# A change to a kernel

A Trainium2 kernel in raw Bass. Each change is traced through the code before it is run; then its result is given, and at the end why.

## The inputs

From the reference program:

~~~python
D_MODEL = 1024
BATCH = 1
SEQ = 1024
DEPTH = 1
PLE_DIM = 256
EPS = 1e-6
HG_HEADS = 4
HG_DK = 128
HG_DV = 128
HG_WIDTH = HG_HEADS * HG_DK
HG_CHUNK = 64
RET_HEADS = 4
RET_DK = 128
RET_DV = 256
RET_QK_WIDTH = RET_HEADS * RET_DK
RET_V_WIDTH = RET_HEADS * RET_DV
RET_CHUNK = 128
ROPE_BASE = 10000.0
IN_SPLITS = [HG_WIDTH, HG_WIDTH, HG_WIDTH, HG_WIDTH,
             RET_QK_WIDTH, RET_QK_WIDTH, RET_V_WIDTH, RET_V_WIDTH,
             D_MODEL, D_MODEL]
IN_TOTAL = sum(IN_SPLITS)
N_GROUPS = 4
EXPERTS_PER_GROUP = 8
N_EXPERTS = N_GROUPS * EXPERTS_PER_GROUP
TOP_K_IN_GROUP = 2
D_EXPERT = 256
kernel_name = 'hybrid_hgrn2_retention_hmoe_block'
_drawn_inputs = setup_inputs
def setup_inputs(seed: int = 0) -> dict:
    key = jax.random.key(seed)
    ks = jax.random.split(key, 24)
    f32 = jnp.float32
    def nrm(k, shape, fan):
        return jax.random.normal(k, shape, f32) * (fan ** -0.5)
    def gain(k, shape):
        return 1.0 + 0.02 * jax.random.normal(k, shape, f32)
    return {
        'x': jax.random.normal(ks[0], (BATCH, SEQ, D_MODEL), f32),
        'p': jax.random.normal(ks[1], (DEPTH, BATCH, SEQ, PLE_DIM), f32),
        'mix_norm': gain(ks[2], (DEPTH, D_MODEL)),
        'w_in': nrm(ks[3], (DEPTH, D_MODEL, IN_TOTAL), D_MODEL),
        'hg_lb_logits': 0.5 * jax.random.normal(ks[4], (DEPTH + 1, HG_WIDTH), f32),
        'hg_norm': gain(ks[5], (DEPTH, HG_DV)),
        'ret_norm': gain(ks[6], (DEPTH, RET_DV)),
        'w_branch_a': nrm(ks[7], (DEPTH, HG_WIDTH, D_MODEL), HG_WIDTH),
        'w_branch_b': nrm(ks[8], (DEPTH, RET_V_WIDTH, D_MODEL), RET_V_WIDTH),
        'w_out': nrm(ks[9], (DEPTH, D_MODEL, D_MODEL), D_MODEL),
        'ffn_norm': gain(ks[10], (DEPTH, D_MODEL)),
        'w_router_group': nrm(ks[11], (DEPTH, D_MODEL, N_GROUPS), D_MODEL),
        'b_router_group': 0.01 * jax.random.normal(ks[12], (DEPTH, N_GROUPS), f32),
        'w_router_expert': nrm(ks[13], (DEPTH, D_MODEL, N_EXPERTS), D_MODEL),
        'b_router_expert': 0.01 * jax.random.normal(ks[14], (DEPTH, N_EXPERTS), f32),
        'w_expert_gate': nrm(ks[15], (DEPTH, N_EXPERTS, D_MODEL, D_EXPERT), D_MODEL),
        'w_expert_up': nrm(ks[16], (DEPTH, N_EXPERTS, D_MODEL, D_EXPERT), D_MODEL),
        'w_expert_down': nrm(ks[17], (DEPTH, N_EXPERTS, D_EXPERT, D_MODEL), D_EXPERT),
        'ple_norm': gain(ks[18], (DEPTH, D_MODEL)),
        'w_ple_gate': nrm(ks[19], (DEPTH, D_MODEL, D_MODEL), D_MODEL),
        'w_ple_proj': nrm(ks[20], (DEPTH, PLE_DIM, D_MODEL), PLE_DIM),
        'final_norm': gain(ks[21], (D_MODEL,)),
    }
def setup_inputs(seed=0):
    import zlib
    import numpy as np
    out = dict(_drawn_inputs(seed))
    spreads = {}
    factors = {'hg_norm': 10.97,
     'ret_norm': 11.892,
     'b_router_group': 6.343,
     'b_router_expert': 14.468,
     'ple_norm': 64.0,
     'final_norm': 7.563,
     'ffn_norm': 3.167}
    for name, (base, spread) in spreads.items():
        noise = np.random.default_rng([zlib.crc32(name.encode()), seed]).standard_normal(out[name].shape)
        drawn = base * np.exp(spread * noise) if base else spread * noise
        out[name] = __import__('jax').numpy.asarray(drawn.astype(out[name].dtype))
    for name, factor in factors.items():
        out[name] = (out[name] * factor).astype(out[name].dtype)
    return out
~~~

## The kernel

This version passes the check below. Parts that the changes do not touch are left out, as marked.

~~~python
from contextlib import ExitStack
import numpy as np
import concourse.bass as bass
import concourse.mybir as mybir
F32 = mybir.dt.float32
F32R = mybir.dt.float32r
F16 = mybir.dt.float16
I32 = mybir.dt.int32
ALU = mybir.AluOpType
ACT = mybir.ActivationFunctionType
AX = mybir.AxisListType
P = 128
S = 1024
D = 1024
KT = D // P
TT = S // P
HALF = 512
EPS = 1e-6
HG_HEADS, HG_DK, HG_DV = 4, 128, 128
HG_CHUNK = 64
HG_NC = S // HG_CHUNK
RET_HEADS, RET_DK, RET_DV = 4, 128, 256
HG_W = HG_HEADS * HG_DV
RET_QK = RET_HEADS * RET_DK
RET_V = RET_HEADS * RET_DV
VW = HG_W + RET_V
HEADS = HG_HEADS + RET_HEADS
HQ, HF, HI, HGATE = 0, HG_W, 2 * HG_W, 3 * HG_W
RQ = 4 * HG_W
RK = RQ + RET_QK
RV = RK + RET_QK
# ... lines 32 to 46 left out
CHUNKS = 3 * EXPERTS
# ... lines 48 to 51 left out
LEAD = 4
# ... lines 53 to 56 left out
    def __init__(self, eng, sem, base=0):
        self.eng, self.sem, self.base, self.n = eng, sem, base, 0
# ... lines 59 to 62 left out
    def wait(self, n=None):
# ... lines 64 to 100 left out
    def sem(self, name):
        self.sems.append(self.nc.alloc_semaphore(f"{self.stage}_{name}"))
        return self.sems[-1]
# ... lines 104 to 107 left out
    for k, (sh, sl, mh, ml) in enumerate(parts):
        nc.tensor.matmul(out, sh, mh, start=(k == 0), stop=False)
        nc.tensor.matmul(out, sh, ml, start=False, stop=False)
        mm = nc.tensor.matmul(out, sl, mh, start=False, stop=(k == n - 1))
    return mm
class Ring:
    def __init__(self, nc, m, kt, w, used, per=1, name="w", slots=None, asked=None, split=None):
        self.nc = nc
        self.raw, self.hi, self.lo = slots or Ring.slots(m, kt, w, name)
        self.asked = asked is not None
        self.loaded = asked or [m.sem(f"{name}_loaded{u}") for u in range(2)]
        self.hi_ok, self.lo_ok = split or (m.sem(name + "_hi_ok"), m.sem(name + "_lo_ok"))
        self.used, self.per = used, per
    @staticmethod
    def slots(m, kt, w, name, raw=None):
# ... lines 123 to 128 left out
    def load(self, sp, i, u, src, kt=KT):
# ... lines 130 to 133 left out
        sp.dma_start(self.raw[:, u, 0:kt], src).then_inc(self.loaded[u], 16)
# ... lines 135 to 139 left out
    def split_lo(self, dve, i, u, kt=KT):
        dve.wait_ge(self.hi_ok, 2 * i + u + 1)
# ... lines 142 to 158 stand in the diff
        gain = m.sb("gain", [P, KT])
        ones, diag = m.sb("ones", [P, P]), m.sb("diag", [P, 2, P])
        stat = m.sb("stat", [P, 4, TT])
        spread = kept["sums"][:].rearrange("p u a b -> p (u a) b")
        sums = m.ps("sums", [P, 4, W])
        x_in = [m.sem(f"x_in{t}") for t in range(TT)]
        first_in = [m.sem(f"first_in{n}") for n in range(QUARTERS)]
        xT_in = {t: m.sem(f"xT_in{t}") for t in range(AHEAD_T, TT)}
        w_in = [m.sem(f"w_in{k}") for k in range(KT)]
        gain_in, ident_in, ones_ok, warmed = m.sem("gain_in"), m.sem("ident_in"), m.sem("ones_ok"), m.sem("warmed")
        warm = m.sb("warm", [P, 1])
        summed, mean_ok, rooted, rstd_ok = m.sem("summed"), m.sem("mean_ok"), m.sem("rooted"), m.sem("rstd_ok")
        plain_hi_ok, plain_lo_ok = m.sem("plain_hi_ok"), m.sem("plain_lo_ok")
        diag_ok, spread_ok, scaled = m.sem("diag_ok"), m.sem("spread_ok"), m.sem("scaled")
# ... lines 173 to 178 stand in the diff
        plain_hi = [ring_hi[:, 0], ring_hi[:, 1], flat(w_hi[:, 1, 0:2, :])]
# ... lines 180 to 193 stand in the diff
            return 2 * SCALED.index(t) + half + 1
# ... lines 195 to 205 stand in the diff
            xT_rows = dram["x_t"].rearrange("(k p) s -> p k s", p=P)
            def load_x(t):
                sp.dma_start(x(t), dram["x"][t * P:(t + 1) * P, :]).then_inc(x_in[t], 16)
            def load_first(n):
                cols = slice(0, AHEAD_T * P)
                sp.dma_start(raw[:, quarter(n), cols], xT_rows[:, quarter(n), cols]).then_inc(first_in[n], 16)
            def load_xT(t):
# ... lines 213 to 223 stand in the diff
            load_step(1)
            load_step(2)
# ... lines 226 to 242 left out
            load_x(2)
# ... lines 244 to 266 stand in the diff
            def plain_high(t, k):
                act.wait_ge(first_in[k // KQ], 16)
                nc.scalar.activation(plain_hi[t][:, k, :], of_tile(raw, t, k), ACT.Copy,
                                     scale=gain[:, k:k + 1]).then_inc(plain_hi_ok, 1)
            def root_of(t):
                act.wait_ge(x_in[t], 16)
                if row_of(t) > 1:
                    act.wait_ge(summed, row_of(t) - 1)
                nc.scalar.activation(ring_raw[:, 0].rearrange("p k c -> p (k c)"), x(t), ACT.Square,
                                     accum_out=stat[:, 0, t:t + 1]).then_inc(summed, 1)
                act.wait_ge(mean_ok, row_of(t))
                nc.scalar.activation(stat[:, 2, t:t + 1], stat[:, 1, t:t + 1], ACT.Sqrt).then_inc(rooted, 1)
            def high(t):
                for half in range(2):
# ... lines 281 to 291 stand in the diff
                nc.scalar.copy(out, src).then_inc(stored[0], 1)
            act.wait_ge(warmed, 1)
            nc.scalar.activation(warm[:], warm[:], ACT.Sqrt).then_inc(warmed, 1)
            step(0)
# ... lines 296 to 298 left out
            for k in range(1, KT):
                step(k)
                for t in range(AHEAD_T):
                    plain_high(t, k)
                if k == KT - 2:
                    root_of(3)
# ... lines 305 to 347 stand in the diff
                                ALU.subtract).then_inc(w_lo_ok, 1)
            def plain_low(t, k):
                dve.wait_ge(plain_hi_ok, plain_at(t, k))
                V.scalar_tensor_tensor(out=plain_lo[t][:, k, :], in0=of_tile(raw, t, k), scalar=gain[:, k:k + 1],
                                       in1=plain_hi[t][:, k, :].bitcast(F32), op0=ALU.mult,
                                       op1=ALU.subtract).then_inc(plain_lo_ok, 1)
            def rstd(t):
                dve.wait_ge(summed, row_of(t))
                V.tensor_scalar(stat[:, 1, t:t + 1], stat[:, 0, t:t + 1], 1.0 / D, EPS,
                                ALU.mult, ALU.add).then_inc(mean_ok, 1)
                dve.wait_ge(rooted, row_of(t))
                V.reciprocal(stat[:, 3, t:t + 1], stat[:, 2, t:t + 1]).then_inc(rstd_ok, 1)
            def diagonal(t):
                j = SCALED.index(t)
                dve.wait_ge(rstd_ok, row_of(t))
                if j == 0:
                    dve.wait_ge(ident_in, 16)
                if j >= 2:
                    dve.wait_ge(spread_ok, j - 1)
                V.tensor_scalar(diag[:, j % 2, :], ident[:], stat[:, 3, t:t + 1], None, ALU.mult).then_inc(diag_ok, 1)
            def scale(t):
# ... lines 369 to 372 left out
                for k in range(KT):
# ... lines 374 to 376 left out
                    if k % 4 == 3:
                        mm.then_inc(scaled, 1)
            def low(t):
                for half in range(2):
                    dve.wait_ge(hT_hi_ok, scaled_at(t, half))
# ... lines 382 to 392 stand in the diff
                V.tensor_copy(out, src).then_inc(stored[1], 1)
            V.memset(ones[:], 1.0).then_inc(ones_ok, 1)
            V.memset(warm[:], 1.0).then_inc(warmed, 1)
            step(0)
# ... lines 397 to 399 left out
            for k in range(1, KT):
# ... lines 401 to 403 left out
                if k == KT - 2:
                    rstd(3)
                    diagonal(3)
            rstd(0)
            scale(3)
            low(3)
# ... lines 410 to 416 stand in the diff
            diagonal(5)
            rstd(2)
            scale(5)
# ... lines 420 to 458 stand in the diff
                pe.wait_ge(ones_ok, 1)
                for _ in range(10):
                    nc.tensor.matmul(spread[:, 3, 0:P], ones[:], ones[:], start=True, stop=True)
            def spread_rstd(t):
                j = SCALED.index(t)
                pe.wait_ge(diag_ok, j + 1)
# ... lines 465 to 477 stand in the diff
                if k == KT - 1:
                    mm.then_inc(full, 1)
            def first_tiles():
                for k in range(KT):
                    pe.wait_ge(w_lo_ok, w_at(0, k))
                    for t in range(AHEAD_T):
# ... lines 484 to 505 stand in the diff
    return [w_in[:, :, c:c + P] for c in cols]
def project_block(nc, pe, ring, kept, i, u, sums, per_done, halves=(0, 1)):
    pe.wait_ge(ring.lo_ok, 2 * i + u + 1)
    for half in halves:
        cols = slice(half * HALF, (half + 1) * HALF)
        mm = three_passes(nc, sums[:, half, :],
                          [(ring.hi[:, u, k, :], ring.lo[:, u, k, :], kept["hT_hi"][:, k, cols],
                            kept["hT_lo"][:, k, cols]) for k in range(KT)])
    if 1 in halves:
        mm.then_inc(per_done, 1)
def hgrn_heads(nc, dram, kept):
# ... lines 517 to 519 left out
    with Memory(nc, "hgrn") as m:
        raw, swapped, copied, swap_ok = kept["raw"], kept["swapped"], kept["copied"], kept["swap_ok"]
# ... lines 522 to 532 left out
        sums = kept["sums"]
# ... lines 534 to 542 left out
        ring = Ring(nc, m, KT, P, projected, slots=kept["weight_slots"], asked=kept["asked"]["hgrn"],
                    split=kept["hgrn_split"])
        values, ident = kept["values"], kept["ident"]
        w_in = dram["w_in"].rearrange("(k p) c -> p k c", p=P)
# ... lines 547 to 563 left out
        def halves(t, h):
            v = t.rearrange("p (n two h) -> p n two h", two=2, h=h)
# ... lines 566 to 572 stand in the diff
                ring.load(sp, i, 0, w_in[:, :, HF + i * HG_DK:HF + (i + 1) * HG_DK])
                ring.load(sp, i, 1, w_in[:, :, HQ + i * HG_DK:HQ + (i + 1) * HG_DK])
            ring.load(sp, HG_HEADS, 0, w_in[:, :, RK:RK + RET_DK])
            ring.load(sp, HG_HEADS, 1, w_in[:, :, RQ:RQ + RET_DK])
# ... lines 577 to 579 left out
        def _(act):
# ... lines 581 to 611 left out
            for i in range(HG_HEADS):
# ... lines 613 to 629 left out
                for half in range(2):
                    act.wait_ge(out_ok, 2 * i + half + 1)
                    nc.scalar.copy(values[:, 4 * half:4 * half + 4, i * HG_DV:(i + 1) * HG_DV],
# ... lines 633 to 639 stand in the diff
            dve.wait_ge(consts, 32)
            nc.vector.tensor_tensor(lb[:, 0, :], logits[:, 0, :], logits[:, 1, :], ALU.subtract).then_inc(bound_d, 1)
# ... lines 642 to 693 left out
            def retention_lo(u):
                dve.wait_ge(kept["reten_split"][0], u + 1)
                nc.vector.tensor_tensor(ring.lo[:, u], ring.raw[:, u], ring.hi[:, u].bitcast(F32),
                                        ALU.subtract).then_inc(kept["reten_split"][1], 1)
# ... lines 698 to 721 left out
        def _(pe):
            def piece(i, u, n, steps=(0, 1, 2, 3)):
# ... lines 724 to 729 stand in the diff
                        pe.wait_ge(q_ok, i)
                    if i >= 2 and u == 0:
                        pe.wait_ge(out_stored, 2 * (i - 1))
                cols = slice(half * HALF, (half + 1) * HALF)
                out = sums[:, 1 - u, half, :]
                for k in [4 * part + step for step in steps]:
                    wh, wl = ring.hi[:, u, k, :], ring.lo[:, u, k, :]
# ... lines 737 to 780 left out
            def output(i, half):
# ... lines 782 to 790 left out
                for c in range(8 * half, 8 * half + 8):
                    nc.tensor.matmul(out(c)[1], chunk(Q[:, i % 2], c), state[:, c, :], start=(c % 8 < 2), stop=False,
                                     skip_group_check=True)
# ... lines 794 to 832 left out
def retention_heads(nc, dram, kept):
    NC = TT
    with Memory(nc, "reten") as m:
        SUMS = TT // RET_HEADS
        sq = m.sb("sq", [P, 2, HALF])
        mean, root, rstd = m.sb("mean", [P, TT, HEADS - 1]), m.sb("root", [P, TT, HEADS - 1]), kept["rstd"]
        raw, swapped, copied, swap_ok = kept["raw"], kept["swapped"], kept["copied"], kept["swap_ok"]
# ... lines 840 to 849 left out
        sums = kept["sums"]
# ... lines 851 to 865 left out
        ring = Ring(nc, m, KT, P, projected, slots=kept["weight_slots"], asked=kept["asked"]["reten"],
                    split=kept["reten_split"])
        values, ident = kept["values"], kept["ident"]
        w_in = dram["w_in"].rearrange("(k p) c -> p k c", p=P)
# ... lines 870 to 874 left out
        def parts_of(i):
            parts = [(values[:, t, 0:HG_W], mean[:, t, 0:HG_HEADS], HG_DV) for t in range(SUMS * i, SUMS * i + SUMS)]
            if i:
                col = HG_W + (i - 1) * RET_DV
# ... lines 879 to 980 left out
        def _(dve):
# ... lines 982 to 994 left out
            def head(i):
# ... lines 996 to 1039 left out
                B11, B12, B21, B22 = ([kept[name][:, 4 * k + i, r * HALF:(r + 1) * HALF].bitcast(F32)
# ... lines 1041 to 1173 left out
def gate_heads(nc, dram, kept):
    NJ = VW // P
    HG_BLOCKS = HG_W // P
    PLAIN, PARTS, SLOTS_W = 4, 7, 4
# ... lines 1178 to 1180 left out
        values, y_hi, y_lo, ident = kept["values"], kept["y_hi"], kept["y_lo"], kept["ident"]
        hT_hi, hT_lo = kept["hT_hi"], kept["hT_lo"]
# ... lines 1183 to 1189 left out
        S1 = board.at("S1", 204, [P, KT // 2, P])
# ... lines 1191 to 1195 left out
        sums = kept["sums"]
# ... lines 1197 to 1204 left out
        w_sums, w_hi_ok, w_lo_ok = m.sem("w_sums"), m.sem("w_hi_ok"), m.sem("w_lo_ok")
# ... lines 1206 to 1210 left out
        w_in = dram["w_in"].rearrange("(k p) c -> p k c", p=P)
# ... lines 1212 to 1220 left out
        def quarter(t, k_half, row_half):
            return t[:, 4 * k_half:4 * k_half + 4, row_half * HALF:(row_half + 1) * HALF]
# ... lines 1223 to 1247 left out
            def store(p):
                sp.wait_ge(silu_ok, PLAIN + 2 * p + 2)
                sp.dma_start(dram["sigs"][p - GATED], staged).then_inc(sig_out, 16)
# ... lines 1251 to 1491 left out
            def product(p, i):
                g = PARTS * p + i
                pe.wait_ge(w_lo_ok, g + 1)
                if i < 2:
                    pe.wait_ge(silu_ok, PLAIN - 1 + 2 * p + i)
                if p == 0 and i in (1, 2, 3, 6):
                    pe.wait_ge(T_in[{1: 2, 2: 1, 3: 3, 6: 4}[i]], 32)
                if i in (4, 5):
                    pe.wait_ge(held, 2 * p + i - 3)
                if i == 6:
                    pe.wait_ge(combined, 5 * p + 2)
                wh, wl = slot(ring.hi, g), slot(ring.lo, g)
                mh, ml = moving(i)
                for k in range(KT // 2):
                    nc.tensor.matmul(bank(i), wh[:, k], mh[:, k], start=(i < 4 and k == 0), stop=False, skip_group_check=True)
                    nc.tensor.matmul(bank(i), wh[:, k], ml[:, k], start=False, stop=False, skip_group_check=True)
                    mm = nc.tensor.matmul(bank(i), wl[:, k], mh[:, k], start=False, stop=(k == KT // 2 - 1),
                                          skip_group_check=True)
                mm.then_inc(used, 1)
# ... lines 1511 to 1533 left out
        self.his = [board.at(f"hi{n}", kib, [P, CHUNK], F32R) for n, kib in enumerate(HI_AT)]
# ... lines 1535 to 1572 left out
def second_part(nc, dram, kept, out):
# ... lines 1574 to 1576 left out
    KD = DE // P
# ... lines 1578 to 1582 left out
        m.sb("room", [P, int(ROOM * 256)])
# ... lines 1584 to 1592 left out
        w_loaded, (w_hi_ok, w_lo_ok) = kept["merge_asked"], kept["merge_split"]
        w_raw, w_hi, w_lo = kept["weight_slots"]
# ... lines 1595 to 1611 left out
        rows = board.at("rows", 80, [P, 2, D])
# ... lines 1613 to 1618 left out
        either, since = board.at("either", 145.8125, [P, T, E], F16), board.at("since", 146.8125, [P, T - 1, E], F16)
# ... lines 1620 to 1649 left out
        summed, mean_ok, rooted, rstd_ok = m.sem("summed"), m.sem("mean_ok"), m.sem("rooted"), m.sem("rstd_ok")
# ... lines 1651 to 1660 left out
        hT_hi, hT_lo = board.at("hT2_hi", 42, [P, 2, KD, P], F32R), board.at("hT2_lo", 44, [P, 2, KD, P], F32R)
# ... lines 1662 to 1667 left out
        hT_hi_ok, hT_lo_ok, y_ok = m.sem("hT_hi_ok"), m.sem("hT_lo_ok"), m.sem("y_ok")
# ... lines 1669 to 1707 left out
        rows_in, stored = [m.sem(f"rows_in{u}") for u in range(2)], [m.sem(f"stored{u}") for u in range(2)]
# ... lines 1709 to 1732 left out
        def products(c, n, half):
            return 4 * c + 2 * n + half + 1
# ... lines 1735 to 1743 left out
        def further(eng, n, before, body, after=None):
# ... lines 1745 to 1787 left out
            V.tensor_tensor(kept["sums"][:, 1, 0], kept["sums"][:, 1, 0], kept["hold"][:, 2], ALU.add).then_inc(last_sum, 1)
# ... lines 1789 to 1963 left out
            def weights():
                dve.wait_ge(exps, 2)
                link(V.reduce_sum(gsum[:], g4s[:], AX.X))
                link(V.reciprocal(gw[:], gsum[:]))
                link(V.tensor_scalar(den[:], p2[:], 1.0, None, ALU.add))
                link(V.reciprocal(inv[:], den[:]))
                link(V.tensor_tensor(weight[:, 0, :], inv[:], gw[:], ALU.mult))
                link(V.tensor_tensor(weight[:, 1, :], weight[:, 0, :], p2[:], ALU.mult))
# ... lines 1972 to 2188 left out
            def load_w(c, n):
                sp.dma_start(part_of(w_raw, c, n), w_ab[n][:, :, c * P:(c + 1) * P]).then_inc(w_loaded[n], 16)
# ... lines 2191 to 2328 left out
            def copy(t, part):
                act.wait_ge(turned_ok[part], t + 1)
                if t >= 2:
                    act.wait_ge(routed, t - 1)
                A.copy(whole[:, t % 2, 4 * part:4 * part + 4, :], banks[:, part, :].rearrange("p (k t) -> p k t", t=P)
                       ).then_inc(copied[part], 1)
# ... lines 2335 to 2365 left out
            def store(e):
                act.wait_ge(chunks.used, chunks.place_of(e, 2) + 1)
                if e >= YS:
                    act.wait_ge(scattered[e % YS], 16 * (e // YS))
                else:
                    act.wait_ge(early_out[e], LOADED + 16)
                for half in range(2):
                    A.copy(y[:, e % YS, half * HALF:(half + 1) * HALF], banks[:, 5 + half, :]).then_inc(y_ok, 1)
# ... lines 2374 to 2929 left out
    dram["rows"] = nc.dram_tensor("rows", [S, D], F32, kind="Internal").ap()
# ... lines 2931 to 2935 left out
        kept = {"ident": top.sb("ident", [P, P])}
        with Memory(nc, "mix") as mix:
            kept["start"] = nc.sbuf_base
            kept["hT_hi"] = mix.sb("hT_hi", [P, KT, S], F32R)
            kept["hT_lo_at"] = nc.sbuf_base
            kept["hT_lo"] = mix.sb("hT_lo", [P, KT, S], F32R)
# ... lines 2942 to 2958 left out
                kept["sums"] = front.ps("sums", [P, 2, 2, HALF])
                with Memory(nc, "heads") as heads:
                    kept["values"] = heads.sb("values", [P, TT, VW])
                    normalised_values(nc, dram, kept)
                    kept["raw"], kept["swapped"] = heads.sb("raw", [P, 2, S]), heads.sb("swapped", [P, 2, S])
# ... lines 2964 to 3005 left out
~~~

## The check

Each version is built for the chip and then run in the instruction-level simulator with its race detector on. The run must end, and the outputs must be finite and agree with the reference within bounds. A version can fail by a data race, a semaphore race, a deadlock, NaN or inf, wrong values, a read of memory that it has not written, or a refusal by the build. The simulator fills memory that was never written with NaN and refuses most reads of bytes that still belong to an earlier tile.

## Change 1, to the kernel above

~~~diff
--- before.py
+++ after.py
@@ -142,17 +142,30 @@
         self.nc.vector.tensor_tensor(self.lo[:, u, 0:kt], self.raw[:, u, 0:kt],
                                      self.hi[:, u, 0:kt].bitcast(F32), ALU.subtract).then_inc(self.lo_ok, 1)
 def normalised_values(nc, dram, kept):
-    W, BLOCKS, QUARTERS = 512, (HI, RV, RV + 512), 4
+    W, QUARTERS = 512, 4
+    HK = KT // 2
     KQ = KT // QUARTERS
     AHEAD_T = 3
     ROWS = (3, 0, 4, 1, 5, 2, 6, 7)
     SCALED = (3, 4, 5, 6, 7, 0, 1, 2)
-    ORDER = {0: tuple(range(TT)), 1: SCALED, 2: SCALED}
+    WEIGHTS = (2, 3, 0, 1)
+    LATE, EARLY_ROWS = slice(S // 2, S), slice(0, S // 2)
+    PARTS = ("T4", "T1", "S1", "S4", "B22", "S2", "T2", "S3", "T3")
+    PRODUCTS = ("A12.B21", "A11.B11", "A22.T4", "S1.T1", "S4.B22", "S2.T2", "S3.T3")
+    FOLLOWED = (2, 3, 0, 1)
+    SUMS = [f"S1 tile {t}" for t in range(3)]
+    SUMS += [f"{name} half {h}" for name in ("T1", "T2", "T4") for h in range(2)]
+    SUMS += [f"S1 tile 3 step {n}" for n in range(3)]
+    SUMS += [f"{name} half {h} step {n}" for name in ("S2", "S4") for n in range(2) for h in range(2)]
+    SUMS += [f"T3 half {h}" for h in range(2)]
+    SUMS += [f"S3 half {h} step {n}" for n in range(3) for h in range(2)]
     with Memory(nc, "vals") as m:
         values, hT_hi, hT_lo, ident = kept["values"], kept["hT_hi"], kept["hT_lo"], kept["ident"]
         ring_raw, ring_hi, ring_lo = kept["weight_slots"]
         raw = nc.alloc_sbuf_tensor_at("vals_xT_raw", [P, KT, S], F32, offset=kept["hT_lo_at"])
+        hi_start = nc.sbuf_base
         w_hi = m.sb("w_hi", [P, 2, KT, W], F32R)
+        w_plain = nc.alloc_sbuf_tensor_at("vals_w_plain", [P, 2, KT, W], F32, offset=hi_start)
         start = nc.sbuf_base
         w_raw = m.sb("w_raw", [P, 2, KT, W])
         w_lo = nc.alloc_sbuf_tensor_at("vals_w_lo", [P, 2, KT, W], F32R, offset=start)
@@ -173,6 +186,11 @@
         hT_hi_ok, hT_lo_ok = m.sem("hT_hi_ok"), m.sem("hT_lo_ok")
         w_hi_ok, w_lo_ok, full = m.sem("w_hi_ok"), m.sem("w_lo_ok"), m.sem("full")
         stored = [m.sem("stored_act"), m.sem("stored_dve")]
+        copies_in = {name: m.sem(f"{name}_in") for name in ("B11", "B21", "B12", "B22")}
+        sum_ok, part_hi_ok, part_lo_ok = m.sem("sum_ok"), m.sem("part_hi_ok"), m.sem("part_lo_ok")
+        ring_start = kept["hT_lo_at"] + KT * S * 4
+        s1_hi, b12, b22_raw = (nc.alloc_sbuf_tensor_at(f"vals_{name}", [P, HK, W], dt, offset=ring_start + n * HK * W * 4)
+                               for n, (name, dt) in enumerate((("s1_hi", F32R), ("b12", F32), ("b22", F32))))
         block = kept["block"]
         def flat(a):
             return a.rearrange("p k c -> p (k c)").rearrange("p (k c) -> p k c", c=P)
@@ -180,14 +198,63 @@
         plain_lo = [ring_lo[:, 0], ring_lo[:, 1], flat(w_hi[:, 1, 2:4, :])]
         def x(t):
             return values[:, t, HG_W:VW]
+        def split_of(tensor, slot):
+            return tensor[:, slot, 0:HK, :], tensor[:, slot, HK:KT, :]
+        def ring_area(tensor):
+            return tensor.rearrange("p u k c -> p (u k c)").rearrange("p (k c) -> p k c", c=W)
+        hi_a, hi_b = split_of(w_hi, 0)
+        lo_a, lo_b = split_of(w_lo, 0)
+        b11_hi, b21_hi = split_of(w_hi, 1)
+        b11_lo, b21_lo = split_of(w_lo, 1)
+        b22_lo = ring_area(ring_lo[:])
+        s2_raw, t2_raw, s3_raw = split_of(w_raw, 1)[0], split_of(w_raw, 0)[0], split_of(w_plain, 1)[1]
+        def pair_of(area, h):
+            return area[:, 2 * h:2 * h + 2, :]
+        def in_rows(t):
+            return x(t).rearrange("p (k c) -> p k c", c=W)
+        rows_of = {"B11": (3, 0), "B21": (1, 2)}
+        s1_raw = values[:, HK:KT, HG_W + W:VW]
+        raws = {"T4": [in_rows(t) for t in rows_of["B21"]], "T1": [in_rows(t) for t in rows_of["B11"]],
+                "S1": [pair_of(s1_raw, h) for h in range(2)], "S4": [pair_of(s1_raw, h) for h in range(2)],
+                "B22": [pair_of(b22_raw, h) for h in range(2)],
+                "S2": [pair_of(s2_raw, h) for h in range(2)],
+                "T2": [pair_of(t2_raw, h) for h in range(2)],
+                "S3": [pair_of(s3_raw, h) for h in range(2)],
+                "T3": [pair_of(b12, h) for h in range(2)]}
+        his = {"T4": hi_a, "T1": lo_b, "S1": s1_hi[:], "S4": b11_hi, "B22": hi_b, "S2": b21_lo, "T2": lo_b,
+               "S3": b11_hi, "T3": hi_a}
+        los = {"T4": hi_b, "T1": b21_hi, "S1": b21_lo, "S4": hi_a, "B22": b22_lo, "S2": b11_lo, "T2": lo_a,
+               "S3": b21_hi, "T3": hi_b}
+        LEFT, RIGHT = slice(0, HK), slice(HK, KT)
+        plain = {"A11": (LEFT, LATE), "A12": (RIGHT, LATE), "A21": (LEFT, EARLY_ROWS), "A22": (RIGHT, EARLY_ROWS)}
+        def operand(name):
+            if name in plain:
+                return hT_hi[:, plain[name][0], plain[name][1]], hT_lo[:, plain[name][0], plain[name][1]]
+            if name == "B11":
+                return b11_hi, b11_lo
+            if name == "B21":
+                return b21_hi, b21_lo
+            return his[name], los[name]
+        def half_of_plain(tensor, name, h):
+            ks, rows = plain[name]
+            return tensor[:, ks.start + 2 * h:ks.start + 2 * h + 2, rows].bitcast(F32)
+        def sum_at(name):
+            return SUMS.index(name) + 1
+        def part_at(name, h):
+            return 2 * PARTS.index(name) + h + 1
+        def done_at(product, place=3):
+            return TT + 4 * PRODUCTS.index(product) + place + 1
+        def out_of(name, j):
+            row, col = {"C11": (HK, 0), "C12": (HK, W), "C21": (0, 0), "C22": (0, W)}[name]
+            return values[:, row + j, HG_W + col:HG_W + col + W]
+        def chain(j):
+            return spread[:, j, :]
         def quarter(n):
             return slice(n * KQ, (n + 1) * KQ)
         def half_of(half):
             return slice(4 * half, 4 * half + 4)
         def of_tile(tile, t, ks):
             return tile[:, ks, t * P:(t + 1) * P]
-        def group(b, t):
-            return b * TT + ORDER[b].index(t)
         def row_of(t):
             return ROWS.index(t) + 1
         def scaled_at(t, half):
@@ -195,11 +262,12 @@
         def plain_at(t, k):
             return AHEAD_T * k + t + 1
         def w_at(b, n):
-            return n + 1 if b == 0 else KT + QUARTERS * (b - 1) + n + 1
+            return n + 1 if b == 0 else KT + WEIGHTS.index(n) + 1
         def store_before(eng, g):
             if g >= 4:
                 eng.wait_ge(stored[g % 2], (g - 4) // 2 + 1)
-        kept["vals_full"] = full
+        kept["vals_full"], kept["vals_done"] = full, done_at("S3.T3")
+        kept["vals_stored"] = stored[1]
         @block.sync
         def _(sp):
             w_rows = dram["w_in"].rearrange("(k p) c -> p k c", p=P)
@@ -213,11 +281,20 @@
                 cols = slice(t * P, (t + 1) * P)
                 sp.dma_start(raw[:, :, cols], xT_rows[:, :, cols]).then_inc(xT_in[t], 16)
             def load_step(k):
-                sp.dma_start(w_raw[:, 0, k, :], w_rows[:, k, BLOCKS[0]:BLOCKS[0] + W]).then_inc(w_in[k], 16)
-            def load_w(b, n):
-                sp.wait_ge(w_hi_ok, w_at(b - 1, n))
-                src = w_rows[:, quarter(n), BLOCKS[b]:BLOCKS[b] + W]
-                sp.dma_start(w_raw[:, b % 2, quarter(n), :], src).then_inc(w_in[n], 16)
+                sp.dma_start(w_raw[:, 0, k, :], w_rows[:, k, HI:HI + W]).then_inc(w_in[k], 16)
+            def load_w(n):
+                sp.wait_ge(w_hi_ok, w_at(0, n))
+                sp.dma_start(w_raw[:, 1, quarter(n), :], w_rows[:, quarter(n), RV:RV + W]).then_inc(w_in[n], 16)
+            def load_rows(name, first_k):
+                for h, t in enumerate(rows_of[name]):
+                    sp.wait_ge(summed, row_of(t))
+                    ks = slice(first_k + 2 * h, first_k + 2 * h + 2)
+                    sp.dma_start(in_rows(t), w_rows[:, ks, RV:RV + W]).then_inc(copies_in[name], 16)
+            def load_area(name, area, first_k):
+                sp.wait_ge(full, AHEAD_T)
+                for h in range(2):
+                    ks = slice(first_k + 2 * h, first_k + 2 * h + 2)
+                    sp.dma_start(pair_of(area, h), w_rows[:, ks, RV + W:RV + 2 * W]).then_inc(copies_in[name], 16)
             load_step(0)
             load_first(0)
             sp.dma_start(gain[:], dram["mix_norm_col"]).then_inc(gain_in, 16)
@@ -244,23 +321,31 @@
             for t in range(6, TT):
                 load_x(t)
                 load_xT(t)
-            for n in range(QUARTERS):
-                load_w(1, n)
-            sp.wait_ge(summed, TT)
+            for n in WEIGHTS:
+                load_w(n)
+            load_area("B12", b12, 0)
+            load_rows("B11", 0)
+            load_area("B22", b22_raw, HK)
+            load_rows("B21", HK)
+            sp.wait_ge(full, done_at("S1.T1"))
             for u, src in enumerate(first_weights(dram, "hgrn")):
                 sp.dma_start(ring_raw[:, u], src).then_inc(kept["asked"]["hgrn"][u], 16)
-            sp.wait_ge(full, TT)
-            for n in range(QUARTERS):
-                load_w(2, n)
         @block.scalar
         def _(act):
-            def weights(b, n):
-                act.wait_ge(w_in[n], 16 * (b + 1))
-                if b == 1:
-                    act.wait_ge(full, AHEAD_T)
-                if b == 2:
-                    act.wait_ge(full, TT)
-                nc.scalar.copy(w_hi[:, b % 2, quarter(n), :], w_raw[:, b % 2, quarter(n), :]).then_inc(w_hi_ok, 1)
+            def weights(n):
+                act.wait_ge(w_in[n], 32)
+                act.wait_ge(full, AHEAD_T)
+                nc.scalar.copy(w_hi[:, 1, quarter(n), :], w_raw[:, 1, quarter(n), :]).then_inc(w_hi_ok, 1)
+            def part_high(name, summed_at=None, room=0):
+                if room:
+                    act.wait_ge(full, room)
+                for h in range(2):
+                    if summed_at:
+                        act.wait_ge(sum_ok, sum_at(summed_at.format(h)))
+                    nc.scalar.copy(pair_of(his[name], h), raws[name][h]).then_inc(part_hi_ok, 1)
+            def keep(name, product, j):
+                act.wait_ge(full, done_at(product, j))
+                nc.scalar.copy(out_of(name, j), sums[:, j, :]).then_inc(stored[0], 1)
             def step(k):
                 act.wait_ge(w_in[k], 16)
                 nc.scalar.copy(w_hi[:, 0, k, :], w_raw[:, 0, k, :]).then_inc(w_hi_ok, 1)
@@ -281,11 +366,10 @@
                     act.wait_ge(scaled, scaled_at(t, half))
                     ks = half_of(half)
                     nc.scalar.copy(of_tile(hT_hi, t, ks), of_tile(raw, t, ks)).then_inc(hT_hi_ok, 1)
-            def store(b, t):
-                act.wait_ge(full, group(b, t) + 1)
-                col = b * W
-                out, src = values[:, t, col:col + W], sums[:, group(b, t) % 4, :]
-                if b == 0 and t < AHEAD_T:
+            def store(t):
+                act.wait_ge(full, t + 1)
+                out, src = values[:, t, 0:W], sums[:, t % 4, :]
+                if t < AHEAD_T:
                     act.wait_ge(rstd_ok, row_of(t))
                     nc.scalar.activation(out, src, ACT.Copy, scale=stat[:, 3, t:t + 1]).then_inc(stored[0], 1)
                     return
@@ -305,43 +389,124 @@
             root_of(0)
             high(3)
             root_of(4)
-            store(0, 0)
+            store(0)
             root_of(1)
             high(4)
             root_of(5)
             root_of(2)
-            store(0, 2)
+            store(2)
             high(5)
             root_of(6)
-            weights(1, 0)
+            weights(WEIGHTS[0])
             high(6)
             root_of(7)
-            store(0, 4)
-            weights(1, 1)
+            store(4)
+            weights(WEIGHTS[1])
             high(7)
-            weights(1, 2)
-            weights(1, 3)
-            store(0, 6)
+            weights(WEIGHTS[2])
+            weights(WEIGHTS[3])
+            store(6)
             high(0)
             high(1)
-            store(1, ORDER[1][0])
+            keep("C11", "A12.B21", 0)
             high(2)
+            for j in range(1, 4):
+                keep("C11", "A12.B21", j)
+            part_high("T4", "T4 half {}", TT)
+            part_high("T1", "T1 half {}")
+            part_high("S1", "S1 tile 3 step 2")
+            act.wait_ge(part_lo_ok, part_at("T1", 1))
+            for j in range(4):
+                keep("C21", "A22.T4", j)
+            part_high("S4", "S4 half {} step 1", done_at("A11.B11"))
+            act.wait_ge(copies_in["B22"], 32)
+            part_high("B22", None, done_at("A22.T4"))
+            for j in range(4):
+                keep("C22", "S1.T1", j)
+            part_high("S2", "S2 half {} step 1", done_at("S1.T1"))
+            part_high("T2", "T2 half {}")
+            for j in range(4):
+                keep("C12", "S4.B22", j)
+            part_high("S3", "S3 half {} step 2", done_at("S4.B22"))
+            part_high("T3", "T3 half {}")
+            act.wait_ge(part_lo_ok, part_at("T3", 1))
             for u in range(2):
                 act.wait_ge(kept["asked"]["hgrn"][u], 16)
                 nc.scalar.copy(ring_hi[:, u], ring_raw[:, u]).then_inc(kept["hgrn_split"][0], 1)
-            weights(2, 0)
-            for j in range(2, TT, 2):
-                store(1, ORDER[1][j])
-                weights(2, j // 2)
-            for j in range(0, TT, 2):
-                store(2, ORDER[2][j])
         @block.vector
         def _(dve):
             V = nc.vector
-            def weights(b, n):
-                dve.wait_ge(w_hi_ok, w_at(b, n))
-                V.tensor_tensor(w_lo[:, b % 2, quarter(n), :], w_raw[:, b % 2, quarter(n), :],
-                                w_hi[:, b % 2, quarter(n), :].bitcast(F32), ALU.subtract).then_inc(w_lo_ok, 1)
+            def weights(n):
+                dve.wait_ge(w_hi_ok, w_at(1, n))
+                V.tensor_tensor(w_lo[:, 1, quarter(n), :], w_raw[:, 1, quarter(n), :],
+                                w_hi[:, 1, quarter(n), :].bitcast(F32), ALU.subtract).then_inc(w_lo_ok, 1)
+            def part_low(name, room=0):
+                if room:
+                    dve.wait_ge(full, room)
+                for h in range(2):
+                    dve.wait_ge(part_hi_ok, part_at(name, h))
+                    V.tensor_tensor(pair_of(los[name], h), raws[name][h], pair_of(his[name], h).bitcast(F32),
+                                    ALU.subtract).then_inc(part_lo_ok, 1)
+            def first_sum(t):
+                dve.wait_ge(scaled, scaled_at(t, 1))
+                V.tensor_tensor(s1_raw[:, :, t * P:(t + 1) * P], of_tile(raw, t, LEFT), of_tile(raw, t, RIGHT),
+                                ALU.add).then_inc(sum_ok, 1)
+            def first_sum_of_split(t):
+                out = s1_raw[:, :, t * P:(t + 1) * P]
+                V.tensor_tensor(out, of_tile(hT_hi, t, LEFT).bitcast(F32), of_tile(hT_hi, t, RIGHT).bitcast(F32),
+                                ALU.add).then_inc(sum_ok, 1)
+                for n, ks in enumerate((LEFT, RIGHT)):
+                    dve.wait_ge(sum_ok, sum_at(f"S1 tile {t} step {n}"))
+                    V.tensor_tensor(out, out, of_tile(hT_lo, t, ks).bitcast(F32), ALU.add).then_inc(sum_ok, 1)
+            def weight_sums():
+                dve.wait_ge(copies_in["B12"], 32)
+                dve.wait_ge(copies_in["B11"], 32)
+                for h in range(2):
+                    V.tensor_tensor(raws["T1"][h], pair_of(b12, h), raws["T1"][h],
+                                    ALU.subtract).then_inc(sum_ok, 1)
+                dve.wait_ge(copies_in["B22"], 32)
+                dve.wait_ge(full, TT)
+                for h in range(2):
+                    dve.wait_ge(sum_ok, sum_at(f"T1 half {h}"))
+                    V.tensor_tensor(raws["T2"][h], raws["B22"][h], raws["T1"][h], ALU.subtract).then_inc(sum_ok, 1)
+                dve.wait_ge(copies_in["B21"], 32)
+                for h in range(2):
+                    dve.wait_ge(sum_ok, sum_at(f"T2 half {h}"))
+                    V.tensor_tensor(raws["T4"][h], raws["T4"][h], raws["T2"][h], ALU.subtract).then_inc(sum_ok, 1)
+            def second_sums():
+                dve.wait_ge(full, done_at("A11.B11"))
+                for h in range(2):
+                    V.tensor_tensor(raws["S2"][h], raws["S1"][h], half_of_plain(hT_hi, "A11", h),
+                                    ALU.subtract).then_inc(sum_ok, 1)
+                for h in range(2):
+                    dve.wait_ge(sum_ok, sum_at(f"S2 half {h} step 0"))
+                    V.tensor_tensor(raws["S2"][h], raws["S2"][h], half_of_plain(hT_lo, "A11", h),
+                                    ALU.subtract).then_inc(sum_ok, 1)
+            def fourth_sums():
+                dve.wait_ge(part_lo_ok, part_at("S1", 1))
+                for h in range(2):
+                    dve.wait_ge(sum_ok, sum_at(f"S2 half {h} step 1"))
+                    V.tensor_tensor(raws["S4"][h], half_of_plain(hT_hi, "A12", h), raws["S2"][h],
+                                    ALU.subtract).then_inc(sum_ok, 1)
+                for h in range(2):
+                    dve.wait_ge(sum_ok, sum_at(f"S4 half {h} step 0"))
+                    V.tensor_tensor(raws["S4"][h], raws["S4"][h], half_of_plain(hT_lo, "A12", h),
+                                    ALU.add).then_inc(sum_ok, 1)
+            def last_weight_sum():
+                for h in range(2):
+                    V.tensor_tensor(raws["T3"][h], raws["B22"][h], raws["T3"][h], ALU.subtract).then_inc(sum_ok, 1)
+            def third_sums():
+                dve.wait_ge(full, done_at("S1.T1"))
+                for h in range(2):
+                    V.tensor_tensor(raws["S3"][h], half_of_plain(hT_hi, "A11", h), half_of_plain(hT_hi, "A21", h),
+                                    ALU.subtract).then_inc(sum_ok, 1)
+                for n, (name, op) in enumerate((("A11", ALU.add), ("A21", ALU.subtract))):
+                    for h in range(2):
+                        dve.wait_ge(sum_ok, sum_at(f"S3 half {h} step {n}"))
+                        V.tensor_tensor(raws["S3"][h], raws["S3"][h], half_of_plain(hT_lo, name, h),
+                                        op).then_inc(sum_ok, 1)
+            def join(name, src, j):
+                V.tensor_tensor(out_of(name, j), src, out_of(name, j), ALU.add).then_inc(stored[1], 1)
             def step(k):
                 dve.wait_ge(w_hi_ok, w_at(0, k))
                 V.tensor_tensor(w_lo[:, 0, k, :], w_raw[:, 0, k, :], w_hi[:, 0, k, :].bitcast(F32),
@@ -382,11 +547,10 @@
                     ks = half_of(half)
                     V.tensor_tensor(of_tile(hT_lo, t, ks), of_tile(raw, t, ks), of_tile(hT_hi, t, ks).bitcast(F32),
                                     ALU.subtract).then_inc(hT_lo_ok, 1)
-            def store(b, t):
-                dve.wait_ge(full, group(b, t) + 1)
-                col = b * W
-                out, src = values[:, t, col:col + W], sums[:, group(b, t) % 4, :]
-                if b == 0 and t < AHEAD_T:
+            def store(t):
+                dve.wait_ge(full, t + 1)
+                out, src = values[:, t, 0:W], sums[:, t % 4, :]
+                if t < AHEAD_T:
                     dve.wait_ge(rstd_ok, row_of(t))
                     V.tensor_scalar(out, src, stat[:, 3, t:t + 1], None, ALU.mult).then_inc(stored[1], 1)
                     return
@@ -410,7 +574,7 @@
             rstd(4)
             diagonal(4)
             rstd(1)
-            store(0, 1)
+            store(1)
             scale(4)
             low(4)
             rstd(5)
@@ -420,39 +584,62 @@
             low(5)
             rstd(6)
             diagonal(6)
-            store(0, 3)
-            weights(1, 0)
+            store(3)
+            weights(WEIGHTS[0])
             scale(6)
             low(6)
             rstd(7)
             diagonal(7)
             scale(7)
             low(7)
-            weights(1, 1)
-            store(0, 5)
+            weights(WEIGHTS[1])
+            store(5)
             diagonal(0)
-            weights(1, 2)
-            weights(1, 3)
+            weights(WEIGHTS[2])
+            weights(WEIGHTS[3])
             diagonal(1)
-            store(0, 7)
+            store(7)
             scale(0)
+            diagonal(2)
+            first_sum(0)
             low(0)
             scale(1)
-            diagonal(2)
+            first_sum(1)
             low(1)
-            store(1, ORDER[1][1])
             scale(2)
+            first_sum(2)
             low(2)
+            weight_sums()
+            part_low("T4", TT)
+            first_sum_of_split(3)
+            part_low("T1", done_at("A12.B21"))
+            for j in range(4):
+                dve.wait_ge(full, done_at("A11.B11", j))
+                dve.wait_ge(stored[0], 4 + j + 1)
+                join("C11", chain(j), j)
+            part_low("S1")
+            second_sums()
+            fourth_sums()
+            last_weight_sum()
+            part_low("S4", done_at("A22.T4"))
+            part_low("B22")
+            part_low("S2")
+            part_low("T2")
+            third_sums()
+            part_low("S3")
+            part_low("T3")
+            for place, j in enumerate(FOLLOWED):
+                dve.wait_ge(full, done_at("S2.T2", place))
+                dve.wait_ge(stored[0], 16 + j + 1)
+                join("C12", chain(j), j)
             for u in range(2):
                 dve.wait_ge(kept["hgrn_split"][0], u + 1)
                 V.tensor_tensor(ring_lo[:, u], ring_raw[:, u], ring_hi[:, u].bitcast(F32),
                                 ALU.subtract).then_inc(kept["hgrn_split"][1], 1)
-            weights(2, 0)
-            for j in range(3, TT, 2):
-                weights(2, j // 2)
-                store(1, ORDER[1][j])
-            for j in range(1, TT, 2):
-                store(2, ORDER[2][j])
+            for place, j in enumerate(FOLLOWED):
+                dve.wait_ge(full, done_at("S3.T3", place))
+                join("C21", chain(j), j)
+                join("C22", chain(j), j)
         @block.tensor
         def _(pe):
             def warm_up():
@@ -465,13 +652,12 @@
                 if j >= 4:
                     pe.wait_ge(scaled, 2 * (j - 4) + 2)
                 nc.tensor.matmul(spread[:, j % 4, 0:P], ones[:], diag[:, j % 2, :], start=True, stop=True).then_inc(spread_ok, 1)
-            SPREAD_AT = {(0, 3, 3): 4, (0, 4, 3): 5, (0, 5, 2): 6, (0, 6, 2): 7, (0, 7, 4): 0, (1, 3, 4): 1, (1, 4, 4): 2}
-            def one_step(b, t, k):
-                plain = b == 0 and t < AHEAD_T
-                sh, sl = (plain_hi[t][:, k, :], plain_lo[t][:, k, :]) if plain else (
+            SPREAD_AT = {(3, 3): 4, (4, 3): 5, (5, 2): 6, (6, 2): 7, (7, 4): 0}
+            def one_step(t, k):
+                sh, sl = (plain_hi[t][:, k, :], plain_lo[t][:, k, :]) if t < AHEAD_T else (
                     hT_hi[:, k, t * P:(t + 1) * P], hT_lo[:, k, t * P:(t + 1) * P])
-                wh, wl = w_hi[:, b % 2, k, :], w_lo[:, b % 2, k, :]
-                out = sums[:, group(b, t) % 4, :]
+                wh, wl = w_hi[:, 0, k, :], w_lo[:, 0, k, :]
+                out = sums[:, t % 4, :]
                 nc.tensor.matmul(out, sh, wh, start=(k == 0), stop=False)
                 nc.tensor.matmul(out, sh, wl, start=False, stop=False)
                 mm = nc.tensor.matmul(out, sl, wh, start=False, stop=(k == KT - 1))
@@ -484,22 +670,64 @@
                         if k == KT - 2 and t == 1:
                             spread_rstd(3)
                         pe.wait_ge(plain_lo_ok, plain_at(t, k))
-                        one_step(0, t, k)
-            def products(b, t):
-                store_before(pe, group(b, t))
+                        one_step(t, k)
+            def products(t):
+                store_before(pe, t)
                 for k in range(KT):
-                    if (b, t, k) in SPREAD_AT:
-                        spread_rstd(SPREAD_AT[b, t, k])
+                    if (t, k) in SPREAD_AT:
+                        spread_rstd(SPREAD_AT[t, k])
                     if k % 4 == 0:
                         pe.wait_ge(hT_lo_ok, scaled_at(t, k // 4))
-                    if b and k % KQ == 0 and t == ORDER[b][0]:
-                        pe.wait_ge(w_lo_ok, w_at(b, k // KQ))
-                    one_step(b, t, k)
+                    one_step(t, k)
+            def product(name, out, j, begin=True, spread_at=None):
+                left, right = name.split(".")
+                (ah, al), (bh, bl) = operand(left), operand(right)
+                cols = slice(j * P, (j + 1) * P)
+                for k in range(HK):
+                    if k == 2 and spread_at is not None:
+                        spread_rstd(spread_at)
+                    nc.tensor.matmul(out, ah[:, k, cols], bh[:, k, :], start=begin and k == 0, stop=False,
+                                     skip_group_check=True)
+                    nc.tensor.matmul(out, ah[:, k, cols], bl[:, k, :], start=False, stop=False, skip_group_check=True)
+                    mm = nc.tensor.matmul(out, al[:, k, cols], bh[:, k, :], start=False, stop=(k == HK - 1),
+                                          skip_group_check=True)
+                mm.then_inc(full, 1)
+            def quarters():
+                pe.wait_ge(w_lo_ok, w_at(1, WEIGHTS[1]))
+                for j in range(4):
+                    store_before(pe, TT + j)
+                    product("A12.B21", sums[:, j, :], j, spread_at={0: 1, 1: 2}.get(j))
+                pe.wait_ge(w_lo_ok, w_at(1, WEIGHTS[3]))
+                pe.wait_ge(scaled, 2 * TT)
+                for j in range(4):
+                    product("A11.B11", chain(j), j)
+                pe.wait_ge(part_lo_ok, part_at("T4", 1))
+                for j in range(4):
+                    pe.wait_ge(hT_lo_ok, scaled_at(j, 1))
+                    pe.wait_ge(stored[0], 4 + j + 1)
+                    product("A22.T4", sums[:, j, :], j)
+                pe.wait_ge(part_lo_ok, part_at("S1", 1))
+                for j in range(4):
+                    pe.wait_ge(stored[0], 8 + j + 1)
+                    product("S1.T1", sums[:, j, :], j)
+                pe.wait_ge(part_lo_ok, part_at("B22", 1))
+                for j in range(4):
+                    pe.wait_ge(stored[0], 12 + j + 1)
+                    product("S4.B22", sums[:, j, :], j, begin=False)
+                pe.wait_ge(part_lo_ok, part_at("T2", 1))
+                for j in FOLLOWED:
+                    pe.wait_ge(stored[1], 4 + j + 1)
+                    product("S2.T2", chain(j), j, begin=False)
+                pe.wait_ge(part_lo_ok, part_at("T3", 1))
+                for place, j in enumerate(FOLLOWED):
+                    pe.wait_ge(stored[1], 8 + place + 1)
+                    product("S3.T3", chain(j), j, begin=False)
+                pe.wait_ge(stored[1], 12 + 4)
             warm_up()
             first_tiles()
-            for b in range(3):
-                for t in ORDER[b][AHEAD_T if b == 0 else 0:]:
-                    products(b, t)
+            for t in range(AHEAD_T, TT):
+                products(t)
+            quarters()
 def first_weights(dram, stage):
     w_in = dram["w_in"].rearrange("(k p) c -> p k c", p=P)
     cols = {"hgrn": (HF, HQ), "reten": (RQ + P, RK + P), "gate": (HGATE + 2 * P, HGATE + 3 * P)}[stage]
@@ -566,7 +794,7 @@
             return v[:, :, 0, :], v[:, :, 1, :]
         @block.sync
         def _(sp):
-            sp.wait_ge(kept["vals_full"], 3 * TT)
+            sp.wait_ge(kept["vals_full"], kept["vals_done"])
             sp.dma_start(masks[:], dram["hg_masks"]).then_inc(consts, 16)
             sp.dma_start(logits[:], dram["hg_lb_logits"]).then_inc(consts, 16)
             for i in range(HG_HEADS):
@@ -633,7 +861,7 @@
                                    outs(i, half)).then_inc(out_stored, 1)
         @block.vector
         def _(dve):
-            dve.wait_ge(kept["vals_full"], 3 * TT)
+            dve.wait_ge(kept["vals_full"], kept["vals_done"])
             nc.vector.memset(scores[:], 0.0).then_inc(zeroed, 1)
             nc.vector.memset(state[:, 0, :], 0.0).then_inc(zeroed, 1)
             nc.vector.memset(lb[:, 3, :], 0.0).then_inc(zeroed, 1)
@@ -724,6 +952,8 @@
                 half, part = PIECES[n]
                 if n == 0 and steps[0] == 0:
                     pe.wait_ge(ring.lo_ok, 2 * i + u + 1)
+                    if i == 0 and u:
+                        pe.wait_ge(kept["vals_stored"], 20)
                     if i and u == 0:
                         pe.wait_ge(sig, 3 * i - 1)
                     if i and u:
~~~

### Trace

1. The diff, in order.
- Constants: `WEIGHTS`, `PARTS`, `PRODUCTS`, `FOLLOWED` and `SUMS` replace `BLOCKS`/`ORDER`. `w_plain` aliases `w_hi`.
- Semaphores `copies_in`, `sum_ok`, `part_hi_ok`, `part_lo_ok`. `s1_hi`, `b12` and `b22_raw` are 8 KiB each from `ring_start`.
- Operand tables over `w_hi`, `w_lo`/`w_raw`, the ring and `values`.
- Sync queue: `load_w`, `load_rows`, `load_area`; the hgrn weights now wait for `S1.T1`.
- ACT: `part_high`, `keep`. DVE: sums, `part_low`, `join`. PE: `product`, `quarters` in `sums` and `spread`.
- hgrn: waits on `vals_done`, plus a PE wait `vals_stored` ≥ 20.

2. Algebra. A11, A12 are the late rows, A21, A22 the early rows. The code gives S1=A21+A22, S2=S1−A11, S4=A12−S2, S3=A11−A21, T1=B12−B11, T2=B22−T1, T3=B22−B12. T4 is computed as B21−T2, the negative of the usual one, so C21 must add A22·T4, and `join("C21", ...)` does add. The chain holds A11·B11, then +S2·T2, then +S3·T3. C11 takes it at the first stage, C12 (S1·T1+S4·B22) at the second, C21 and C22 at the third. `out_of` puts C11/C12 in rows 4–7 and C21/C22 in rows 0–3, matching `LATE` and `EARLY_ROWS`. The formula is correct.

3. Counts. `full`: 8 tiles + 7·4 = 36 = `done_at("S3.T3")`. `stored[0]`: 4 stores, C11→8, C21→12, C22→16, C12→20. `stored[1]`: 4, C11→8, C12→12, C21/C22→20. The offsets 4, 8, 12, 16 in the waits and the final 20 agree. `sum_ok`: the DVE program runs S1 tiles 0–2, T1, T2, T4, S1 tile 3 (three), S2 (four), S4 (four), T3, S3 (six), exactly the order of `SUMS`. `part_high` and `part_low` are both called in `PARTS` order.

4. PSUM. Does A11·B11 overwrite a spread bank still being read? `pe.wait_ge(scaled, 2 * TT)` covers all scale reads. On the chain, S2·T2 for j=2,3,0,1 waits `stored[1]` at 7, 8, 5, 6, which are the C11 joins of those j. S3·T3 waits 9..12 by place, and C12 joins run in the same order. On `sums`, each product after A12·B21 waits for the keep of its j; S4·B22 with `begin=False` waits 13..16, the C22 keeps. Starting flags: the PSUM page of the Trainium skill says the bits persist until the next clearing matmul, so later unflagged products add. The begins for A11·B11 and S1·T1 clear their own banks. Accumulation holds.

5. Handover to hgrn. `piece` writes `sums[:, 1 - u, half, :]`, so u=0 uses chain banks 2, 3. The last PE wait is `stored[1]` ≥ 16: the four joins for j=2 and j=3. For u=1, banks 0, 1 wait 20. `FOLLOWED` begins with 2, 3 for this reason. The wait is guarded by `n == 0 and steps[0] == 0`; the call order is left out.

6. Slot 0 of the weight buffers. T4 hi goes to `hi_a` after `full` ≥ 8, lo to `hi_b` likewise. T1 hi goes to `lo_b` later on ACT. T2 raw is in `w_raw` slot 0 left, the same bytes as `lo_a`; `weight_sums` waits `TT` first. S4 lo reuses `hi_a` and B22 hi reuses `hi_b`, each after A22·T4. T2 hi reuses `lo_b` behind the S1·T1 wait of S2. T3 takes `hi_a`/`hi_b` after S4·B22. No stale operand is left here.

7. Slot 1. S2 raw lies on `b11_lo`, written after A11·B11. S1 lo lies on `b21_lo`; the earlier T1 low waited for A12·B21. S2 hi replaces it after S1·T1. S4 hi takes `b11_hi` after A11·B11, S3 hi after S4·B22. S3 raw lies on `b21_hi`, which held T1 lo; `third_sums` waits S1·T1. Each in-place low waits for the matching `part_hi_ok`.

8. Ring area. `plain_hi`/`plain_lo` occupy it for tiles 0 and 1; `load_area` waits `full` ≥ 3. Is `b22_raw` the same bytes as `b22_lo`? The slot layout is left out; if raw, hi, lo follow one another, it is an exact in-place overlap. Then last reads of raw B22 (T2 sum, `last_weight_sum`, ACT copy) all precede `part_low("B22")`. `s1_hi` on ring raw is freed by the S1·T1 wait before the hgrn DMA. `b12` on ring hi is freed by the T3 low wait before ACT copies. Ring lo is rewritten after DVE has seen S2·T2. These waits fit that layout.

9. `values`. B11 is loaded into rows 3, 0 after their Square (`summed` 1, 2), B21 into rows 1, 2 after 4, 6. `s1_raw` occupies rows 4–7, second half; DVE has passed `rstd(7)` by then. C12 goes onto those bytes after S4·B22. C21 overwrites T1/T4 raws; ACT first waits for T1 low, which follows T4 low and all sums that read those raws on DVE. C22 follows in the same rows.

10. First reads and same-engine reads. `first_sum(0)` reads `raw` between scale and `low(0)`, waiting `scaled`; `low(0)` overwrites `raw` later. The tile 3 sum reads `hT_lo` written by DVE, with no direct wait on it; PE waited `hT_lo_ok` before its tile 3 product, and DVE waited `full` ≥ 8, so the order is closed. Does `third_sums` have the left half of early `hT_lo`? PE waited `scaled_at(j, 1)`, later than half 0, before A22·T4. The chained sums wait on `sum_ok` step by step, a semaphore being one of the cures that the VectorE page of the Trainium skill gives for a same-engine read after a write.

11. Deadlock. A12·B21 j=0 spreads tile 1 at k=2; `diagonal(1)` precedes `store(7)`. At j=1 tile 2 is spread; `diagonal(2)` follows `scale(0)`, whose spread was at tile 7, k=4. ACT blocks on `keep("C11", ..., 0)` before `high(2)`, but product j=0 does not need `high(2)`. Later, T4 low → A22·T4 → C21 keeps → S1·T1 → C22 keeps → S4·B22 only go forward; S4 and B22 parts need A11·B11 and A22·T4, already issued. DVE's hgrn split needs ring loads released at S1·T1. No cycle shows.

12. Semaphores and build. `w_in[n]` goes to 32 only after ACT consumed its first 16. The two copies on one `copies_in` are awaited at the full 32. Matmul operands are F32R views (`s1_hi`, `w_hi`, `w_lo`, ring lo as before); raw sums use F32 views. Products span one 512-column bank. The SBUF additions are aliases, so no room is added.

13. Forecast. No fault follows from the printed lines. The riskiest access is the unflagged S2·T2 accumulation into chain banks that DVE reads, closed by `pe.wait_ge(stored[1], 4 + j + 1)`. The remaining doubt is the unseen ring layout and the lifetime of the kept semaphore. A pass is expected.

Verdict before the run: it passes the check (chance of passing: 77 in 100).

### Result

The version passed the check.

## Why change 1 passed

A near version failed with a semaphore race:

~~~text
SemaphoreRace: SP (I-89) increments semaphore 142:vals_w_in2 from 16 to 32 and is not ordered after Activation (I-132)'s wait for it >= 16, which can be met by SP (I-66) (incremented it to 16) and also by this update: on hardware the wait may pass after either.
~~~

From that version to this one:

~~~diff
--- before.py
+++ after.py
@@ -284,4 +284,5 @@
                 sp.dma_start(w_raw[:, 0, k, :], w_rows[:, k, HI:HI + W]).then_inc(w_in[k], 16)
             def load_w(n):
+                sp.wait_ge(w_hi_ok, w_at(0, n))
                 sp.dma_start(w_raw[:, 1, quarter(n), :], w_rows[:, quarter(n), RV:RV + W]).then_inc(w_in[n], 16)
             def load_rows(name, first_k):
~~~

The easiest break was the reuse of the `w_in` semaphores. `load_step(k)` raises `w_in[k]` to 16, and `step(k)` on ACT waits with `act.wait_ge(w_in[k], 16)`. `load_w(n)` raises the same semaphore to 32 for n in `WEIGHTS` = (2, 3, 0, 1).

`sp.wait_ge(w_hi_ok, w_at(0, n))` keeps that right. `w_at(0, 2)` is 3, so SP issues the second load only after ACT's third copy has raised `w_hi_ok`, and that copy follows ACT's wait for 16.

The near version lacks only this line. Its message names `vals_w_in2`, the first n in `WEIGHTS`: SP I-66 raises it to 16, SP I-89 to 32, and Activation I-132's wait for 16 could be met by either. The rule that a wait must not be reachable by a later unordered increment comes from the message. The Trainium skill's DMA page explains the danger: two DMAs in flight on one semaphore can fill its count before the earlier one has fully landed.

The second load writes `w_raw[:, 1, ...]` and `step` reads `w_raw[:, 0, k, :]`, so the line orders the increments and does not free a buffer. The kernel before the change had the same guard as `sp.wait_ge(w_hi_ok, w_at(b - 1, n))`.

On a chip. No chip run of this version is shown, and a pass in the simulator leaves that open.

The trace in hindsight. The forecast was right. Step 12 reached the deciding point with "`w_in[n]` goes to 32 only after ACT consumed its first 16", though it did not quote the `load_w` wait that makes this so, and step 13 called the chain accumulation the riskiest access instead. The counts in steps 3 to 5 hold on recounting: 36 for `full`, 20 for both `stored` semaphores, and 16 after the joins for j=2 and j=3. Step 8 rested on the left-out ring layout and step 5 on the left-out call order of `piece`; the pass settles both for the simulator only.

To carry over. When a change reloads a buffer through a semaphore that already served an earlier load, check that the second DMA is issued only after the wait for the first count has passed or after the increments that this wait counts have landed, even where the two loads write different slots.
